# A change to a kernel

A Trainium2 kernel in raw Bass. Each change is traced through the code before it is run; then its result is given, and at the end why.

## The inputs

From the reference program:

~~~python
D_MODEL = 1024
BATCH = 1
SEQ = 256
DEPTH = 2
DEC_BATCH = 1
DEC_SEQ = 256
PAST_LEN = 128
GRID_W = 64
Q_BLOCK = 128
ROPE_THETA = 10000.0
EPS = 1e-6
N_HEADS_A = 8
N_KV_HEADS_A = 2
HEAD_DIM_A = 64
N_HEADS_B = 8
QK_NOPE_DIM = 64
QK_ROPE_DIM = 32
V_DIM_B = 64
Q_LORA = 256
KV_LORA = 128
WIDTH_A = N_HEADS_A * HEAD_DIM_A
WIDTH_B = N_HEADS_B * V_DIM_B
D_MIX = WIDTH_A + WIDTH_B
KV_WIDTH_A = N_KV_HEADS_A * HEAD_DIM_A
D_IN = WIDTH_A + 2 * KV_WIDTH_A + Q_LORA + KV_LORA + QK_ROPE_DIM
D_FF = 2816
CONV_W = 3
N_MOD = 6
kernel_name = "hybrid_gqa_mla_convffn_encoder"
_drawn_inputs = setup_inputs
def setup_inputs(seed: int = 0) -> dict:
    key = jax.random.key(seed)
    ks = jax.random.split(key, 24)
    f32 = jnp.float32
    def nrm(k, shape, scale):
        return jax.random.normal(k, shape, f32) * scale
    def gain(k, shape):
        return 1.0 + 0.02 * jax.random.normal(k, shape, f32)
    return {
        "x_prompt": nrm(ks[0], (BATCH, SEQ, D_MODEL), 1.0),
        "x_sample": nrm(ks[1], (DEC_BATCH, DEC_SEQ, D_MODEL), 1.0),
        "c_prompt": nrm(ks[2], (BATCH, D_MODEL), 1.0),
        "c_sample": nrm(ks[3], (DEC_BATCH, D_MODEL), 1.0),
        "w_ada": nrm(ks[4], (DEPTH, D_MODEL, N_MOD * D_MODEL), 0.02),
        "b_ada": nrm(ks[5], (DEPTH, N_MOD * D_MODEL), 0.01),
        "g_attn": gain(ks[6], (DEPTH, D_MODEL)),
        "w_in": nrm(ks[7], (DEPTH, D_MODEL, D_IN), D_MODEL ** -0.5),
        "g_q_a": gain(ks[8], (DEPTH, HEAD_DIM_A)),
        "g_k_a": gain(ks[9], (DEPTH, HEAD_DIM_A)),
        "g_cq": gain(ks[10], (DEPTH, Q_LORA)),
        "w_uq": nrm(ks[11], (DEPTH, Q_LORA, N_HEADS_B * (QK_NOPE_DIM + QK_ROPE_DIM)), Q_LORA ** -0.5),
        "g_ckv": gain(ks[12], (DEPTH, KV_LORA)),
        "w_ukv": nrm(ks[13], (DEPTH, KV_LORA, N_HEADS_B * (QK_NOPE_DIM + V_DIM_B)), KV_LORA ** -0.5),
        "g_out_a": gain(ks[14], (DEPTH, WIDTH_A)),
        "g_out_b": gain(ks[15], (DEPTH, WIDTH_B)),
        "w_o": nrm(ks[16], (DEPTH, D_MIX, D_MODEL), D_MIX ** -0.5),
        "g_ffn": gain(ks[17], (DEPTH, D_MODEL)),
        "w_up": nrm(ks[18], (DEPTH, D_MODEL, 2 * D_FF), D_MODEL ** -0.5),
        "conv_w": nrm(ks[19], (DEPTH, CONV_W, 2 * D_FF), CONV_W ** -0.5),
        "conv_b": nrm(ks[20], (DEPTH, 2 * D_FF), 0.01),
        "w_down": nrm(ks[21], (DEPTH, D_FF, D_MODEL), D_FF ** -0.5),
        "g_final": gain(ks[22], (D_MODEL,)),
    }
def setup_inputs(seed=0):
    import zlib
    import numpy as np
    out = dict(_drawn_inputs(seed))
    spreads = {}
    factors = {'g_attn': 8.0,
     'g_q_a': 8.0,
     'g_k_a': 8.0,
     'g_cq': 8.0,
     'g_ckv': 6.842,
     'g_out_a': 7.082,
     'g_out_b': 7.209,
     'g_ffn': 5.532,
     'conv_b': 8.0,
     'g_final': 2.821}
    for name, (base, spread) in spreads.items():
        noise = np.random.default_rng([zlib.crc32(name.encode()), seed]).standard_normal(out[name].shape)
        drawn = base * np.exp(spread * noise) if base else spread * noise
        out[name] = __import__('jax').numpy.asarray(drawn.astype(out[name].dtype))
    for name, factor in factors.items():
        out[name] = (out[name] * factor).astype(out[name].dtype)
    return out
~~~

## The kernel

This version passes the check below. Parts that the changes do not touch are left out, as marked.

~~~python
from contextlib import ExitStack
import concourse.bass as bass
import numpy as np
from concourse import mybir
F32 = mybir.dt.float32
F32R = mybir.dt.float32r
ALU = mybir.AluOpType
ACT = mybir.ActivationFunctionType
AX_X = mybir.AxisListType.X
P = 128
D_MODEL = 1024
DEPTH = 2
SEQ = 256
NSEQ = 2
T = NSEQ * SEQ
TT = T // P
KD = D_MODEL // P
# ... lines 18 to 21 left out
HD = 64
# ... lines 23 to 30 left out
N_MOD = 6
# ... lines 32 to 54 left out
    S_UP.append(_at)
    S_DOWN.append(_at + 2 * _n)
    _at += 2 * _n + KD
SLOTS = _at
def width(n):
    s = n % SLOTS
    if KD // 2 <= s < KD:
        return 2 * CHUNKS[1][1]
    if s == S_UQ + 1:
        return SLOT // 2
    return GROUPS[-1] * P if s >= S_DOWN[-1] else SLOT
assert sum(GROUPS) == FT
PC_GATTN = 0
PC_GFFN = PC_GATTN + KD
PC_GOUT = PC_GFFN + KD
PC_GCQ = PC_GOUT + KD
PC_GCKV = PC_GCQ + 2
PC_BADA = PC_GCKV + 1
PC_CW = PC_BADA + N_MOD * KD
PC_CB = PC_CW + 3 * 2 * FT
NPC = PC_CB + 2 * FT
SHIFT_A, SCALE_A, GATE_A, SHIFT_F, SCALE_F, GATE_F = range(N_MOD)
PAIRS = [("a", s, (p, p + 4)) for s in range(NSEQ) for p in range(4)]
PAIRS += [("b", s, (h, h + 1)) for s in range(NSEQ) for h in range(0, HEADS, 2)]
NP = len(PAIRS)
NA = NP // 2
def pair_tile(j):
    group, _, heads = PAIRS[j]
    return heads[0] if group == "a" else KD // 2 + heads[0] // 2
UQ_NOPE = HEADS // 2
UQ_TILES = UQ_NOPE + HEADS // 4
QR_BLOCKS = [(c, x, u) for c in range(2) for x in range(2) for u in range(2)]
N_EVENTS = 3 * KD // 2
SUM_BANK = (6, 6, 4)
GROUP_COLUMNS = (slice(0, T), slice(0, SEQ), slice(SEQ, T))
S_BANK, PT_BANK, QT_BANK, O_BANK = (0, 2), 4, 6, 7
Y_BANKS = ((0, 1), (3, 2))
QK_BLOCKS = [(0, 0, 8), (1, 8, 2)]
ORDER = [(0, SCALE_A), (0, SCALE_F), (0, GATE_A), (0, SHIFT_F), (0, GATE_F),
         (1, SHIFT_A), (1, SCALE_A), (1, GATE_A), (1, SCALE_F), (1, SHIFT_F), (1, GATE_F)]
READY = [(0, SCALE_A), (0, GATE_A), (0, SHIFT_F), (0, SCALE_F)] + ORDER[4:]
ADA_NUMBER = {v: n for n, v in enumerate(READY)}
ADA_RING = 4
STREAMED = (2, 3)
# ... lines 99 to 105 stand in the diff
    if n in STREAMED:
        return K_PE + KD * STREAMED.index(n) + j
    i = DVE_SLOTS.index((n, j))
    return i if i < K_PE else i + N_PE
PC_FIRST = PC_BADA + 2 * KD
HALVED = (4, 5, 6, 7, 8, 10)
def ada_half(n, q):
    return (n + q // 4) % 2
TAIL = KD - 4
N_UPD = TAIL + 2 * (KD - TAIL)
def ada_plan():
    plan = [(("first", k), k // KD, 1) for k in range(KD - 3, KD)]
    plan += [(("in", 1), 6, 2), (("in", 3), S_UQ, 1)]
    plan += [(("stream", i), S_WO - 1, 1) for i in range(N_PE)]
    plan += [(("att", 0), S_WO - 1, 1), (("wo", 0), S_WO, 1)]
    ups = [[1, 1, 1, 2, 1, 1, 1, 1], [1, 2, 1, 2, 1, 2, 1, 1], [2, 2, 1, 1, 0, 0]]
    downs = [[0, 1, 1, 1, 1, 1, 1, 2], [0, 1, 1, 1, 1, 1, 1, 2], [0] * 8]
    for g in range(len(GROUPS)):
        plan += [(("up", g, i), S_UP[g] + 2 * i, n) for i, n in enumerate(ups[g])]
        plan += [(("down", g, m), S_DOWN[g] + m, n) for m, n in enumerate(downs[g])]
    plan = [((0,) + key, at, n) for key, at, n in plan]
    plan += [((1, "in", n), SLOTS + at, takes) for n, at, takes in ((0, 4, 2), (1, 6, 2), (3, S_UQ, 1))]
    plan += [((1, "wo", 0), SLOTS + S_WO, 1)]
    plan += [((1, "up", 0, i), SLOTS + S_UP[0] + 2 * i, 1) for i in range(GROUPS[0])]
    return plan
ADA_PLAN = ada_plan()
ADA_TAKES = {key: n for key, _, n in ADA_PLAN}
ADA_SLOT_AT = [0] * KD + [at for _, at, n in ADA_PLAN for _ in range(n)]
N_ADA = KD * len(ORDER)
assert len(ADA_SLOT_AT) == N_ADA, len(ADA_SLOT_AT)
AHEAD = 2 * RING
def behind(k):
    at = ADA_SLOT_AT[k - ADA_RING]
    if k < KD + ADA_RING:
        return (-1, -1, RING + 1, RING + 2)[k - KD]
    attention = at - at % SLOTS + S_WO - 1
    return min(at + AHEAD, attention + RING + 1) if at <= attention else at + AHEAD
ADA_BEHIND = [behind(k) for k in range(KD, N_ADA)]
ADA_BEHIND = [max(ADA_BEHIND[:k + 1]) for k in range(len(ADA_BEHIND))]
assert ADA_BEHIND[-1] < DEPTH * SLOTS
def plan_banks(L, count):
    use = {}
    def take(key, bank):
        use[key] = (bank, count[bank])
# ... lines 150 to 184 left out
def encoder_kernel(nc, x_t, c_t, c_wide, w_slots, first_slots, ada_slots, params, g_qk, g_fin, tables, q_table, ident_d, y_t):
    ctx = ExitStack()
    with ctx:
        base = [16512]
        def sem(name):
            return ctx.enter_context(nc.semaphore(name))
# ... lines 191 to 207 left out
        c_all = put("c_all", [P, NSEQ, SLOT])
# ... lines 209 to 216 left out
        mod = put("mod", [P, DEPTH, N_MOD, KD, NSEQ])
        cact = put("cact", [P, KD, NSEQ])
# ... lines 219 to 222 left out
        ident = put("ident", [P, P])
# ... lines 224 to 231 left out
        sel_t = put("sel_t", [P, NSEQ])
        part = put("part", [P, 2, KD, NSEQ])
        unread = put("unread", [P, 6 * DEPTH + 1])
        assert base[0] <= nc.sbuf_usable_end, base[0]
        qn = put("qn", [P, HEADS // 2, T], at=at_h)
        qr = put("qr", [P, HEADS // 2, T], at=at_h + 8192)
        kr_t = put("kr_t", [P, T], at=at_h + 16384)
        nmx = put("nmx", [P, NP, 4], at=at_h + 18432)
        rsum = put("rsum", [P, NP, 4], at=at_h + 18688)
        rinv = put("rinv", [P, NP, 4], at=at_h + 18944)
        q_t4 = put("q_t4", [P, 4, SEQ], at=at_h + 20480)
        kn = put("kn", [P, HEADS // 2, T], at=at_h + 24576)
        ga_hi = put("ga_hi", [P, KD // 2, T], F32R, at=at_proj)
        ga_lo = put("ga_lo", [P, KD // 2, T], F32R, at=at_proj + 8192)
        vb = put("vb", [P, TT, HEADS, HD], at=at_act)
        at_att = at_act + 8192
        ct_hi = put("ct_hi", [P, 2, T], F32R, at=at_att)
        ct_lo = put("ct_lo", [P, 2, T], F32R, at=at_att + 4096)
        ct_kv = put("ct_kv", [P, TT, D_IN], F32R, at=at_proj)
        spare_hi = put("spare_hi", [P, SPARE, SLOT], F32R, at=at_att)
        spare_lo = put("spare_lo", [P, SPARE, SLOT], F32R, at=at_att + 8192)
        prob = put("prob", [P, 2, 4, SEQ], at=at_att)
        prob_t = put("prob_t", [P, 2, 2, 2, SEQ], at=at_att + 8192)
        q_t = put("q_t", [P, 2, SEQ], at=at_att + 16384)
        ka_t = put("ka_t", [P, T], at=at_att + 18432)
        ssq_b = put("ssq_b", [P, T], at=at_att + 18432)
        kr_pad = put("kr_pad", [P, TT, 4, ROT], at=at_att + 20480)
        kr_cos = put("kr_cos", [P, TT, ROT], at=at_att + 22528)
        kr_tmp = put("kr_tmp", [P, TT, ROT], at=at_att + 23040)
        o_sq = put("o_sq", [P, 2, SEQ], at=at_att + 22528)
        first_raw = put("first_raw", [P, KD, SLOT], at=at_act)
        xn = put("xn", [P, 4, T], at=at_o)
        first_prod = put("first_prod", [P, SLOT], at=at_o + 8192)
        xg = put("xg", [P, KD, SEQ], at=at_o)
        y_tok = put("y_tok", [P, 2, D_MODEL], at=at_h)
        sq_x = put("sq_x", [P, 2, T], at=at_o + 10240)
        junk = put("junk", [P, 512], at=at_o)
        sq0 = put("sq0", [P, KD, T], at=at_proj)
        sq_qk = put("sq_qk", [P, TT, HEADS * HD], at=at_o)
        rope_tmp = put("rope_tmp", [P, TT, HEADS * HD], at=at_o + 8192)
        q_rot = put("q_rot", [P, 2, 2, T], at=at_o + 8192)
        att_prod = put("att_prod", [P, D_MODEL], at=at_o + 8192)
        sq_k = proj[:, :, C_V:C_V + P]
        c_pad = ada_prod[:, 0:KD * 32].rearrange("p (k c) -> p k c", k=KD)
        sel = sel_t[:]
        scale_bias = part[:, 1].rearrange("p k s -> p (k s)")[:, 0:KD]
# ... lines 278 to 285 stand in the diff
        ps = ctx.enter_context(nc.psum_tensor("ps", [P, 8, 512], F32))
        def qk_stat(r, h0, nh):
            return st_qk[:, r, :].rearrange("p (t h) -> p t h", t=TT)[:, :, h0:h0 + nh]
        cos_a = tab[:, 0, 0:2 * HD].rearrange("p (e d) -> p e d", e=2)
        sin_a = tab[:, 1, 0:2 * HD].rearrange("p (e d) -> p e d", e=2)
        def latent(part, i):
            if i == 2:
                return ct_kv[:, :, part * P:part * P + P]
            return (ct_hi, ct_lo)[part][:, i, :].rearrange("p (t c) -> p t c", t=TT)
        def latent_bank(i):
            return ps[:, LAT_BANK[i], :].rearrange("p (t c) -> p t c", t=TT)
        def cg(L):
            return cg_sg[:, L, 0]
        def sg_t(L):
            return cg_sg[:, L, 1]
        cos_b = tab[:, 0, 2 * HD:].rearrange("p (e d) -> p e d", e=2)
        sin_b = tab[:, 1, 2 * HD:].rearrange("p (e d) -> p e d", e=2)
        c_landed = sem("c_landed")
        first_landed = [sem(f"first_landed{k}") for k in range(KD)]
        columns_full = sem("columns_full")
        columns_taken = sem("columns_taken")
        vector_full = sem("vector_full")
        vector_done = sem("vector_done")
        scale_bias_ready = sem("scale_bias_ready")
        par_first_landed = sem("par_first_landed")
        par_landed = sem("par_landed")
        x_landed = [sem(f"x_landed{q}") for q in range(KD // 2)]
        sq0_ready = sem("sq0_ready")
        sq0_summed = sem("sq0_summed")
        sums0_full = sem("sums0_full")
        c_exp_ready = sem("c_exp_ready")
        c_wide_landed = sem("c_wide_landed")
        ident_landed = sem("ident_landed")
        loaded = sem("loaded")
        tables_landed = sem("tables_landed")
        tables_ready = sem("tables_ready")
        raw_landed = [sem(f"raw_landed{j}") for j in range(RING)]
        raw_free = sem("raw_free")
        first_half_hi = sem("first_half_hi")
        first_half_done = sem("first_half_done")
        last_half_done = sem("last_half_done")
        scale_ready = sem("scale_ready")
        hi_done = sem("hi_done")
        split_done = sem("split_done")
        quarter_done = sem("quarter_done")
        slot_free = sem("slot_free")
        ada_landed = [sem(f"ada_landed{j}") for j in range(4)]
        ada_used = sem("ada_used")
        ada_streamed = sem("ada_streamed")
# ... lines 335 to 340 stand in the diff
        free = [sem(f"bank_free{b}") for b in range(8)]
        const_ready = sem("const_ready")
        ssum_ready = sem("ssum_ready")
        sums_full = sem("sums_full")
        roots_full = sem("roots_full")
        rstd_ready = sem("rstd_ready")
        root_ready = sem("root_ready")
        xn_ready = sem("xn_ready")
        h_hi_ready = sem("h_hi_ready")
        h_ready = sem("h_ready")
        sq_q = sem("sq_q")
        lat_sq = sem("lat_sq")
        lat_ready = sem("lat_ready")
        ct_hi_ready = sem("ct_hi_ready")
        ct_ready = sem("ct_ready")
        qk_sq = sem("qk_sq")
        qk_ms = sem("qk_ms")
        qk_root = sem("qk_root")
        qk_ready = sem("qk_ready")
        kr_ready = sem("kr_ready")
        q_table_landed = sem("q_table_landed")
        krt_ready = sem("krt_ready")
        ka_ready = sem("ka_ready")
        qt_ready = sem("qt_ready")
        q_rot_ready = sem("q_rot_ready")
        qr_landed = sem("qr_landed")
        max_ready = sem("max_ready")
        exp_ready = sem("exp_ready")
        va_ready = sem("va_ready")
        qt_full = sem("qt_full")
        s_full = sem("s_full")
        pt_full = sem("pt_full")
        o_full = sem("o_full")
        o_done = sem("o_done")
        pt_ready = sem("pt_ready")
        rows_scaled = sem("rows_scaled")
        o_summed = sem("o_summed")
        last_sq = sem("last_sq")
        group_sum = sem("group_sum")
        group_root = sem("group_root")
        on_ready = sem("on_ready")
        on_hi_ready = sem("on_hi_ready")
        ot_ready = sem("ot_ready")
        x_upd = sem("x_upd")
# ... lines 385 to 401 left out
        def wait_full(eng, L, key, plus=0):
            eng.wait_ge(full[bank(key)], n_use(L, key) + 1 + plus)
        def wait_free(eng, L, key, plus=0):
# ... lines 405 to 407 left out
        def event(e):
            if e < KD // 2:
                return e, slice(0, T), ga_hi[:, e, :], ga_lo[:, e, :]
            s, p = divmod(e - KD // 2, KD // 2)
# ... lines 412 to 503 left out
        def _(pool):
# ... lines 505 to 559 left out
            for L in range(DEPTH):
# ... lines 561 to 580 left out
                if L == 0:
# ... lines 582 to 584 left out
                    nc.gpsimd.tensor_copy(c_pad[:, :, 0:NSEQ], cact[:])
# ... lines 586 to 589 left out
                def add_squares(j):
# ... lines 591 to 596 left out
                    else:
                        nc.gpsimd.tensor_tensor(o_sq[:, 0, :], o_t[:, k, c], o_t[:, k, c], ALU.mult)
                        nc.gpsimd.drain()
                        nc.gpsimd.tensor_tensor(total, total, o_sq[:, 0, :], ALU.add)
# ... lines 601 to 616 left out
                nc.gpsimd.tensor_tensor(ssum[:, SEQ:T], ssum[:, SEQ:T], sq_x[:, (N_UPD - 1) % 2, SEQ:T], ALU.add)
# ... lines 618 to 629 left out
        def _(pe):
            mm = nc.tensor.matmul
# ... lines 632 to 635 left out
            def product(out, stat, mov, first, last, release=0):
                hh = mm(out, stat[0], mov[0], start=first, stop=False)
                hl = mm(out, stat[0], mov[1], start=False, stop=False)
# ... lines 639 to 642 left out
                return mm(out, stat[1], mov[0], start=False, stop=last)
            def norm_sums(n, s):
                pe.wait_ge(ssum_ready, 2 * (n - 1) + s + 1)
                for t in range(2):
                    last = mm(ps[:, 6 + s, SEQ + t:SEQ + t + 1], ssum[:, (2 * s + t) * P:(2 * s + t + 1) * P], ones[:, 0:1],
                              start=True, stop=True)
                last.then_inc(sums_full, 1)
            def norm_roots(n, s):
                pe.wait_ge(rstd_ready, 2 * (n - 1) + s + 1)
                for t in range(2):
                    last = mm(ps[:, 6 + s, t * P:t * P + P], rstd[:, 2 * s + t:2 * s + t + 1].broadcast_to([P, P]), ident[:],
# ... lines 654 to 664 left out
            def latent_transposes(L, i):
                wait_free(pe, L, ("lat", i))
                for t in range(TT):
                    last = nc.tensor.transpose(ps[:, LAT_BANK[i], t * P:t * P + P], proj[:, t, i * P:i * P + P], ident[:])
# ... lines 669 to 716 left out
            def keep_warm(n, b):
                for _ in range(n):
                    mm(ps[:, b, P:2 * P], ones[:], ones[:], start=True, stop=True)
            pe.wait_ge(const_ready, 1)
            keep_warm(13, 5)
            def columns(j):
# ... lines 723 to 727 left out
                for r in range(2):
                    raw = first_raw[:, j, :] if r == 0 else ada_raw[:, j % 4, :]
                    for g in range(4):
                        last = mm(ps[32 * g:32 * g + 32, b, 0:2 * P], c_pad[:, 4 * r + g, :], raw[:, g * 2 * P:(g + 1) * 2 * P],
                                  start=r == 0, stop=r == 1)
                last.then_inc(columns_full, 1)
            def column_sums(j):
                b = 4 + j % 2
                pe.wait_ge(columns_taken, j + 1)
                for f in range(2):
                    at = 2 * P + f * NSEQ
                    last = mm(ps[:, b, at:at + NSEQ], part_sb(j)[:, f * P:f * P + P], sel, start=True, stop=True)
                last.then_inc(vector_full, 1)
            def x_sums(q):
                pe.wait_ge(sq0_summed, q + 1)
                for g in range(4):
                    last = mm(ps[32 * g:32 * g + 32, 6, 0:T], ones[:, 0:32], sq0[:, 2 * q, :], start=q == 0,
# ... lines 745 to 756 left out
            for L in range(DEPTH):
# ... lines 758 to 786 left out
                for s in range(NSEQ if L > 0 else 0):
# ... lines 788 to 829 left out
                def key_transposes():
                    wait_free(pe, L, "kat")
                    pe.wait_ge(qk_ready, len(QK_BLOCKS) * (L + 1))
                    for t in range(TT):
                        last = nc.tensor.transpose(ps[:, bank("kat"), t * P:t * P + P], proj[:, t, C_K:C_K + P], ident[:])
# ... lines 835 to 837 left out
                    for t in range(TT):
                        last = nc.tensor.transpose(ps[:, bank("krt"), t * P:t * P + P],
                                                   kr_pad[:, t].rearrange("p r d -> p (r d)"), ident[:])
                    last.then_inc(full[bank("krt")], 1)
                def fill(j):
                    pe.wait_ge(qt_ready, NA * L + j)
# ... lines 844 to 848 left out
                    for r in range(FILLS[L]):
                        _, s, heads = PAIRS[j + r]
                        for q in range(2):
                            last = nc.tensor.transpose(ps[:, QT_BANK, r * SEQ + q * P:r * SEQ + q * P + P],
                                                       proj[:, 2 * s + q, C_Q + heads[0] * P:C_Q + heads[0] * P + P], ident[:])
# ... lines 854 to 886 left out
                def scores(j):
                    group, s, heads = PAIRS[j]
                    c = slice(s * SEQ, (s + 1) * SEQ)
                    if group == "a":
                        pe.wait_ge(qt_ready, NA * L + j + 1)
# ... lines 892 to 901 left out
                    if j == NA:
                        pe.wait_ge(krt_ready, L + 1)
                        pe.wait_ge(qr_landed, 16 * len(QR_BLOCKS) * (L + 1))
                    for q in range(2):
# ... lines 906 to 911 left out
                        for n, (st, mv) in enumerate(parts):
                            for u in range(2):
                                r = slice(64 * u, 64 * u + 64)
                                last = mm(ps[:, S_BANK[j % 2] + u, q * SEQ:(q + 1) * SEQ], st[r], mv[r], start=n == 0,
                                          stop=n == len(parts) - 1)
                    last.then_inc(s_full, 1)
                def prob_transposes(j):
# ... lines 919 to 923 left out
                    for u in range(2):
                        for q in range(2):
                            for k in range(2):
                                last = nc.tensor.transpose(ps[:, PT_BANK + u, k * SEQ + q * P:k * SEQ + q * P + P],
                                                           prob[:, j % 2, 2 * u + q, k * P:k * P + P], ident[:])
                                if j == 0 and u + q + k == 0:
                                    last.then_inc(slot_free, 1)
                    last.then_inc(pt_full, 1)
                def outputs(j):
                    group, s, heads = PAIRS[j]
                    if j == 0:
                        pe.wait_ge(va_ready, 2 * L + 2)
                        pe.wait_ge(free[O_BANK], n_use(L, ("key", 3)) + 1)
                    pe.wait_ge(o_done, NP * L + j)
                    if L == 0 and j < 4 * len(STREAMED):
                        stream_select(j)
                    pe.wait_ge(pt_ready, NP * L + j + 1)
                    for k in range(2):
                        for u in range(2):
                            v = va[:, 2 * s + k, u, :] if group == "a" else vb[:, 2 * s + k, heads[u], :]
                            last = mm(ps[64 * u:64 * u + 64, O_BANK, 0:SEQ], v, prob_t[:, j % 2, u, k, :],
                                      start=(k == 0), stop=(k == 1))
                    last.then_inc(o_full, 1)
                def group_sums(n):
                    pe.wait_ge(o_summed, (NP - 1) * L + (NA, NA + 4, NP - 1)[n])
                    if n == 0:
                        pe.wait_ge(qt_ready, NA * (L + 1))
                        pe.wait_ge(part_taken, 4 * len(STREAMED))
                    elif n == 1:
                        pe.wait_ge(on_ready, N_EVENTS * L + KD // 2)
                    else:
                        pe.wait_ge(last_sq, L + 1)
                    total = ssum if n == 0 else ssq_b
                    movs = [total[:, GROUP_COLUMNS[n]]] + ([o_sq[:, 1, :]] if n == 2 else [])
                    for i, mov in enumerate(movs):
                        for g in range(4):
                            last = mm(sum_view(n)[32 * g:32 * g + 32, :], ones[:, 0:32], mov, start=i == 0, stop=i == len(movs) - 1)
                    last.then_inc(group_sum, 1)
                def stream_products(h):
                    if h == 0:
                        pe.wait_ge(c_padded, 2)
                    if h + 2 < NA:
                        pe.wait_ge(qt_ready, h + 3)
                    pe.wait_ge(part_taken, h)
                    for r in range(2):
                        k = K_PE + 2 * h + r
                        pe.wait_ge(ada_landed[k % 4], 16 * (k // 4 + 1))
                        for g in range(4):
                            last = mm(ps[32 * g:32 * g + 32, QT_BANK, 0:SEQ], c_pad[:, 4 * r + g, :],
                                      ada_raw[:, k % 4, g * SEQ:(g + 1) * SEQ], start=r == 0, stop=r == 1)
# ... lines 974 to 983 stand in the diff
                for i in range(NP + 3):
                    if i < NP:
                        scores(i)
                    if i + 1 < NA and (i + 1) % FILLS[L] == 0:
                        fill(i + 1)
                    if i == 0:
                        expand_values(2)
                        expand_values(3)
                        expand_keys(0)
                    if i == 1:
                        expand_keys(1)
                        expand_keys(2)
                    if i == 2:
                        expand_keys(3)
                    if i == NP:
                        out_part(L, 0, (0,))
                    if i == NP + 1:
                        out_part(L, 0, (1,))
                        group_sums(1)
                    if 0 <= i - 2 < NP:
                        prob_transposes(i - 2)
                    if 0 <= i - 3:
                        outputs(i - 3) if i < NP + 2 else None
                    if L == 0 and 0 <= i - 1 < 4 * len(STREAMED):
                        stream_products(i - 1)
                    if i == NA + 3:
                        group_sums(0)
                out_part(L, 0, (2, 3))
                outputs(NP - 1)
                out_part(L, 1, range(KD // 2))
                group_sums(2)
                out_part(L, 2, range(KD // 2))
                out_part(L, 3, range(KD // 2))
                for m in range(TAIL):
                    out_part(L, m, range(KD // 2, KD), int(m > 0))
                norm_tail(2 * L + 1, lambda m, s, release: half_out(L, m, s, release))
                for g, n in enumerate(GROUPS):
                    peeled = 0
                    if g == 0:
                        peeled = 1
                        def up_part(s, i, half, k, release):
                            c = slice(s * SEQ, (s + 1) * SEQ)
                            key = ("up", 0, i, half)
                            j = (L * SLOTS + S_UP[0] + 2 * i + half) % RING
# ... lines 1028 to 1074 left out
            def token_tiles(k):
                pe.wait_ge(xg_ready, k + 1)
                for t in range(2):
                    last = nc.tensor.transpose(ps[:, Y_BANKS[t][k // 4], k % 4 * P:k % 4 * P + P], xg[:, k, t * P:t * P + P], ident[:])
# ... lines 1079 to 1085 left out
            for t in range(2):
                mm(ps[:, 7, SEQ + t:SEQ + t + 1], ssum[:, (2 + t) * P:(3 + t) * P], ones[:, 0:1], start=True, stop=False)
                if t == 0:
                    pe.wait_ge(sq_ready, N_UPD * 2 * DEPTH)
                last = mm(ps[:, 7, SEQ + t:SEQ + t + 1], sq_x[:, (N_UPD - 1) % 2, (2 + t) * P:(3 + t) * P], ones[:, 0:1],
# ... lines 1091 to 1094 left out
        def _(act):
# ... lines 1096 to 1105 left out
            def make_h(n, s, k0, k1):
                L, half = divmod(n, 2)
# ... lines 1108 to 1111 left out
                for k in range(k0, k1):
                    act.wait_ge(xn_ready, 16 * n + 8 * s + k + 1)
                    A(h_hi[:, k, c], xn[:, k % 4, c], ACT.Identity, bias=mod[:, L, sh, k, s:s + 1]).then_inc(h_hi_ready, 1)
            def square(n, e):
# ... lines 1116 to 1119 left out
                if e >= TAIL:
                    s, m = divmod(e - TAIL, KD - TAIL)
# ... lines 1122 to 1182 left out
            act.dma_start(ident[:], ident_d).then_inc(ident_landed, 16)
# ... lines 1184 to 1191 left out
            def take_columns(j):
                act.wait_ge(columns_full, j + 1)
                nc.scalar.copy(part_sb(j), ps[:, 4 + j % 2, 0:2 * P]).then_inc(columns_taken, 1)
            def take_vectors(j):
                at = 2 * P
                act.wait_ge(vector_full, j + 1)
                A(mod[:, 0, SCALE_A, j, :], ps[:, 4 + j % 2, at + NSEQ:at + 2 * NSEQ], ACT.Identity,
                  bias=scale_bias[:, j:j + 1], scale=par[:, 0, PC_GATTN + j:PC_GATTN + j + 1]).then_inc(scale_ready, 1)
                A(mod[:, 0, SHIFT_A, j, :], ps[:, 4 + j % 2, at:at + NSEQ], ACT.Identity,
# ... lines 1201 to 1203 left out
            def first_hi(k):
                for s in range(NSEQ):
                    c = slice(s * SEQ, (s + 1) * SEQ)
                    act.wait_ge(xn_ready, 2 * k + s + 1)
                    A(h_hi[:, k, c], xn[:, k % 4, c], ACT.Identity,
                      bias=mod[:, 0, SHIFT_A, k, s:s + 1]).then_inc(h_hi_ready, 1)
# ... lines 1210 to 1250 left out
            for L in range(DEPTH):
# ... lines 1252 to 1327 left out
                def copy_outputs(j):
                    _, s, _ = PAIRS[j]
                    act.wait_ge(o_full, NP * L + j + 1)
                    nc.scalar.copy(o_t[:, pair_tile(j), s * SEQ:(s + 1) * SEQ], ps[:, O_BANK, 0:SEQ]).then_inc(o_done, 1)
                def take_part(h):
                    act.wait_ge(ada_streamed, 2 * (h + 1))
                    if h >= 3:
                        act.wait_ge(stream_full, h - 2)
                    nc.scalar.copy(part_sb(h), ps[:, QT_BANK, 0:SEQ]).then_inc(part_taken, 1)
                take_values(0)
                take_values(1)
                for i in range(NP + 2):
                    if i == 0:
                        take_values(2)
                    if i == NA + 4:
# ... lines 1343 to 1354 left out
                    if L == 0 and i != 2 and 0 <= i - 1 < 4 * len(STREAMED):
# ... lines 1356 to 1360 left out
                    if (L > 0 and 0 <= i - 3 < NA) or i - 3 == ACT_OUTPUT:
# ... lines 1362 to 1366 left out
                    if NA + 5 <= i <= NP:
                        output_hi(L, i - NA - 5)
# ... lines 1369 to 1420 left out
        def _(dve):
# ... lines 1422 to 1430 left out
            def ada_part(n, j, s, out):
# ... lines 1432 to 1434 left out
                V.scalar_tensor_tensor(out=out[:], in0=ada_raw[:, j % 4, :], scalar=1.0, in1=c_all[:, s, :],
                                       op0=ALU.mult, op1=ALU.mult, accum_out=mod[:, L, v, j, s:s + 1])
                V.drain()
                if s == NSEQ - 1:
                    dve.sem_inc(ada_used, 1)
                    if j == KD - 1:
                        finish(L, v, mod[:, L, v, :, :])
# ... lines 1442 to 1448 left out
            def ada_slot(n, j, out=ada_prod):
                for s in range(NSEQ):
                    ada_part(n, j, s, out)
            c_half = [None]
            def silu_to_psum(half):
                for s in range(NSEQ):
# ... lines 1455 to 1457 left out
            def ada_half_slot(n, q):
# ... lines 1459 to 1463 left out
                for t in range(2):
                    for s in range(NSEQ):
# ... lines 1466 to 1471 left out
                if q == KD - 1:
                    V.tensor_tensor(mod[:, L, v, :, :], part[:, 0], part[:, 1], ALU.add)
                    V.drain()
                    finish(L, v, mod[:, L, v, :, :])
            def finish(L, v, total):
                m = mod[:, L, v, :, :]
                bias = par[:, L, PC_BADA + v * KD:PC_BADA + (v + 1) * KD]
                V.tensor_tensor(m, total, bias.rearrange("p (k o) -> p k o", o=1).broadcast_to([P, KD, NSEQ]), ALU.add)
                V.drain()
                if v in (SCALE_A, SCALE_F):
                    g0 = PC_GATTN if v == SCALE_A else PC_GFFN
                    V.tensor_scalar(m, m, 1.0, None, ALU.add)
                    V.drain()
                    V.tensor_tensor(m, m, par[:, L, g0:g0 + KD].rearrange("p (k o) -> p k o", o=1).broadcast_to(
                        [P, KD, NSEQ]), ALU.mult)
                    V.drain()
                dve.sem_inc(mod_ready, 1)
# ... lines 1489 to 1491 left out
            def scaled(n, s, k):
                L, half = divmod(n, 2)
# ... lines 1494 to 1496 left out
                V.scalar_tensor_tensor(out=xn[:, k % 4, c], in0=x[:, k, c],
                                       scalar=mod[:, L, (SCALE_A, SCALE_F)[half], k, s:s + 1],
                                       in1=ps[:, 6 + s, 0:SEQ], op0=ALU.mult, op1=ALU.mult).then_inc(xn_ready, 1)
            def residual(n, s, k):
                L, half = divmod(n, 2)
                c = slice(s * SEQ, (s + 1) * SEQ)
                dve.wait_ge(h_hi_ready, 16 * n + 8 * s + k + 1)
                V.scalar_tensor_tensor(out=h_lo[:, k, c], in0=xn[:, k % 4, c],
                                       scalar=mod[:, L, (SHIFT_A, SHIFT_F)[half], k, s:s + 1],
                                       in1=h_hi[:, k, c].bitcast(F32), op0=ALU.add, op1=ALU.subtract).then_inc(h_ready, 1)
# ... lines 1507 to 1512 left out
            def norm(n, key, half_key, gate, between):
                L = (n - 1) // 2
                def update(e):
                    s, m = divmod(e - TAIL, KD - TAIL)
# ... lines 1517 to 1584 left out
            def add_square(n, e):
# ... lines 1586 to 1590 left out
                V.tensor_tensor(ssum[:, c], ssum[:, c], sq_x[:, e % 2, c], ALU.add)
                V.drain()
                dve.sem_inc(sq_q, 1)
            def update_half(L, key, m, v, s):
                wait_full(dve, L, key)
                c = slice(s * SEQ, (s + 1) * SEQ)
                V.scalar_tensor_tensor(out=x[:, m, c], in0=ps[:, bank(key), c], scalar=mod[:, L, v, m, s:s + 1],
                                       in1=x[:, m, c], op0=ALU.mult, op1=ALU.add)
# ... lines 1599 to 1601 left out
            def update_x(L, key, k, v, plus=0, done=True):
                wait_full(dve, L, key, plus)
                for s in range(NSEQ):
                    c = slice(s * SEQ, (s + 1) * SEQ)
                    if type(k) is int:
                        xs, gate = x[:, k, c], mod[:, L, v, k, s:s + 1]
                    else:
                        xs, gate = x[:, bass.ds(k, 1), c], mod[:, L, v, bass.ds(k, 1), s]
                    V.scalar_tensor_tensor(out=xs, in0=ps[:, bank(key), c], scalar=gate, in1=xs,
                                           op0=ALU.mult, op1=ALU.add)
# ... lines 1612 to 1616 left out
            def add_x(q):
                dve.wait_ge(sq0_ready, q + 1)
                V.tensor_tensor(sq0[:, 2 * q, :], sq0[:, 2 * q, :], sq0[:, 2 * q + 1, :], ALU.add)
# ... lines 1620 to 1623 left out
            V.tensor_scalar(part[:, 0], part[:, 0], 1.0, None, ALU.add)
# ... lines 1625 to 1629 left out
            V.tensor_copy(c_pad[:, :, 0:NSEQ], cact[:])
# ... lines 1631 to 1634 left out
            V.tensor_reduce(out=sel, in_=ident[:].rearrange("p (j c) -> p c j", j=4)[:, 0:NSEQ, :], op=ALU.add, axis=AX_X)
# ... lines 1636 to 1639 left out
            V.tensor_scalar(scale_bias, par[:, 0, PC_BADA + SCALE_A * KD:PC_BADA + (SCALE_A + 1) * KD], 1.0, None, ALU.add)
# ... lines 1641 to 1647 left out
            for k in range(KD):
                dve.wait_ge(scale_ready, k + 1)
                for s in range(NSEQ):
# ... lines 1651 to 1653 left out
                    V.scalar_tensor_tensor(out=xn[:, k % 4, c], in0=x[:, k, c], scalar=mod[:, 0, SCALE_A, k, s:s + 1],
                                           in1=ps[:, 6, c], op0=ALU.mult, op1=ALU.mult).then_inc(xn_ready, 1)
                for s in range(NSEQ):
                    c = slice(s * SEQ, (s + 1) * SEQ)
                    dve.wait_ge(h_hi_ready, 2 * k + s + 1)
                    V.scalar_tensor_tensor(out=h_lo[:, k, c], in0=xn[:, k % 4, c], scalar=mod[:, 0, SHIFT_A, k, s:s + 1],
                                           in1=h_hi[:, k, c].bitcast(F32), op0=ALU.add,
                                           op1=ALU.subtract).then_inc(h_ready, 1)
                if k == KD - 3:
                    dve.wait_ge(c_all_ready, NSEQ)
# ... lines 1664 to 1666 left out
            for L in range(DEPTH):
# ... lines 1668 to 1680 left out
                def rotate(b):
# ... lines 1682 to 1697 left out
                    V.tensor_reduce(out=qk_stat(0, h0, nh),
                                    in_=(sq_qk[:] if b == 0 else sq_k).rearrange("p t (h d) -> p t h d", d=HD),
                                    op=ALU.add, axis=AX_X)
                    V.drain()
                    dve.sem_inc(qk_ms, 1)
                    for t in range(TT):
                        V.tensor_tensor(head_tile(b, t), head_tile(b, t), rope_tmp[:, t, 0:nh * HD], ALU.add)
# ... lines 1705 to 1739 left out
                                    ALU.mult)
                V.drain()
                for t in range(TT):
                    dve.sem_inc(free[4 + t], 1)
                def twice(ap):
                    return ap.rearrange("p t (o d) -> p t o d", o=1).broadcast_to([P, TT, 2, ap.shape[-1]])
                V.tensor_tensor(kr_pad[:, :, 0::2, :], twice(kr_cos[:]), twice(kr_tmp[:]), ALU.add)
                for f in range(2):
                    V.tensor_tensor(kr_pad[:, :, 1::2, f * ROT // 2:(f + 1) * ROT // 2], twice(rot_view(kr_cos[:], 1 - f)),
                                    twice(rot_view(kr_tmp[:], 1 - f)), ALU.add)
                V.drain()
                dve.sem_inc(kr_ready, 1)
                ada_at(L, ("in", 2))
                for i in range(2):
                    latent_lo(i)
                rotate(1)
                scale_heads(1)
                for b in range(2):
                    dve.sem_inc(free[b], 1)
                ada_at(L, ("in", 3))
                latent_lo(2)
                if L == 0:
                    dve.wait_ge(q_table_landed, 16)
                def halves(ap):
                    return ap.rearrange("p (s t) -> p s t", s=NSEQ)
                def take_fill(j):
                    n = FILLS[L]
                    dve.wait_ge(qt_full, NA * L + j + n)
                    if j >= 2 * n:
                        dve.wait_ge(s_full, NP * L + j - n)
                    if L == 0:
                        V.tensor_copy(q_t[:, j % 2, :], ps[:, QT_BANK, 0:SEQ])
                    else:
                        V.tensor_copy(q_t4[:, j % 4:j % 4 + 2, :].rearrange("p r c -> p (r c)"), ps[:, QT_BANK, 0:T])
                    V.drain()
                    dve.sem_inc(qt_ready, n)
                take_fill(0)
                for a in range(HEADS // 4):
                    key = ("uq", UQ_NOPE + a)
                    wait_full(dve, L, key)
                    for c in range(2):
                        V.tensor_tensor(halves(q_rot[:, c, a, :]), halves(ps[:, bank(key), :]),
                                        tq[:, c:c + 1, :].broadcast_to([P, NSEQ, SEQ]), ALU.mult)
# ... lines 1783 to 1792 stand in the diff
                    V.tensor_reduce(out=nmx[:, j, :], in_=ps[:, b:b + 2, :].rearrange("p u (q k) -> p (u q) k", q=2),
                                    op=ALU.max, axis=AX_X, negate=True).then_inc(max_ready, 1)
                def take_values(t):
                    key = ("val", t)
                    wait_full(dve, L, key)
                    V.tensor_copy(vb[:, t].rearrange("p h d -> p (h d)"), ps[:, bank(key), :])
                    V.drain()
                    dve.sem_inc(free[bank(key)], 1)
                def take_keys(p):
                    key = ("key", p)
                    wait_full(dve, L, key)
                    V.tensor_copy(kn[:, p, :], ps[:, bank(key), :])
                    V.drain()
                    dve.sem_inc(free[bank(key)], 1)
                def scale_rows(j):
                    dve.wait_ge(exp_ready, 4 * (NP * L + j + 1))
                    V.reciprocal(rinv[:, j, :], rsum[:, j, :])
                    V.drain()
                    V.tensor_tensor(prob[:, j % 2], prob[:, j % 2],
                                    rinv[:, j, :].rearrange("p (c o) -> p c o", o=1).broadcast_to([P, 4, SEQ]),
                                    ALU.mult).then_inc(rows_scaled, 1)
                def take_outputs(j):
                    _, s, _ = PAIRS[j]
                    k, c = pair_tile(j), slice(s * SEQ, (s + 1) * SEQ)
                    o = ps[:, O_BANK, 0:SEQ]
# ... lines 1818 to 1825 stand in the diff
                for i in range(NP + 1):
                    if i < NP:
                        maxima(i)
                    if i + 1 < NA and (i + 1) % FILLS[L] == 0:
                        take_fill(i + 1)
                    if i == 0:
                        take_values(3)
                    if i == 0 and L > 0:
                        take_keys(0)
                    if i == 1 and L == 0:
                        take_keys(1)
                    if i >= 1:
# ... lines 1838 to 1843 stand in the diff
                        n, j = DVE_SLOTS[taken[0]]
                        dve.wait_ge(qr_landed, 16 * len(QR_BLOCKS))
                        ada_part(n, j, i - NA, att_prod)
                        taken[0] += ADA_TAKES[(L, "att", 0)] * (i - NA + 1) // NSEQ
                    if NA + 4 <= i < NP:
                        output_scaled(L, i - NA - 4)
                    if i == NP - 2:
                        output_lo(L, 0)
                    if i == NP - 1:
                        output_lo(L, 1)
                    if i == NP:
                        output_lo(L, 2)
                        output_lo(L, 3)
                take_outputs(NP - 2)
                for e in range(KD // 2, KD):
                    output_scaled(L, e)
                take_outputs(NP - 1)
                for e in range(KD // 2, KD):
                    output_lo(L, e)
                for e in range(KD, N_EVENTS):
                    output_scaled(L, e)
                for e in range(KD, N_EVENTS):
                    output_lo(L, e)
                V.memset(ssum[:], 0.0)
                V.drain()
                norm(2 * L + 1, lambda m: ("wo", m), lambda i: ("wo_half", i), GATE_A, lambda m: ada_at(L, ("wo", m)))
                c_half[0] = None
                for g, n in enumerate(GROUPS):
                    first = sum(GROUPS[:g])
                    def tile(i, quad):
                        e = i % 2
                        at = 4 * quad + (first + i)
                        for half in range(2):
                            key = ("up", g, i, half)
                            b = bank(key)
                            dve.wait_ge(mid_tap, 8 * quad + (2 * (L * FT + first + i) + half + 1))
                            for tap, (dst, src) in ((0, (1, 0)), (2, (0, 1))):
                                u3 = u_sb[:, e, half, :].rearrange("p (s t) -> p s t", s=2)
                                p3 = ps[:, b, :].rearrange("p (s t) -> p s t", s=2)
                                V.scalar_tensor_tensor(
                                    out=u3[:, :, dst:dst + SEQ - 1], in0=p3[:, :, src:src + SEQ - 1],
                                    scalar=par[:, L, bass.ds(at + (PC_CW + tap * 2 * FT + half * FT), 1)],
                                    in1=u3[:, :, dst:dst + SEQ - 1], op0=ALU.mult, op1=ALU.add)
                                V.drain()
# ... lines 1888 to 1909 left out
def _tables():
    out = []
    for d in (HD, ROT):
# ... lines 1913 to 1918 left out
        axis = 2 if d == HD else 1
        cos = np.stack([c, c], axis).reshape(2, P, d).transpose(1, 0, 2).reshape(P, 2 * d)
        sin = np.stack([-s, s], axis).reshape(2, P, d).transpose(1, 0, 2).reshape(P, 2 * d)
# ... lines 1922 to 1930 left out
def _pack(inp):
# ... lines 1932 to 1935 left out
    c_t = cs.reshape(NSEQ, KD, P).transpose(2, 1, 0)
# ... lines 1937 to 1947 left out
    for n in STREAMED:
# ... lines 1949 to 1966 left out
        at = S_IN + S_CHUNK[c]
# ... lines 1968 to 1993 left out
    ins = {
        "x_t": x_t, "c_t": c_t, "c_wide": np.broadcast_to(cs, (P, NSEQ, D_MODEL)), "w_slots": slots.reshape(DEPTH * SLOTS, P, SLOT),
        "first_slots": first_tiles[0], "ada_slots": ada,
        "params": np.concatenate(par, -1), "g_qk": np.broadcast_to(gqk, (P, *gqk.shape)),
        "g_fin": _columns(f["g_final"], KD), "tables": _tables(), "q_table": _query_table(), "ident": np.eye(P, dtype=np.float32),
    }
    return {k: np.ascontiguousarray(v) for k, v in ins.items()}
def kernel(**inputs):
# ... lines 2002 to 2006 left out
    y = nc.dram_tensor("y_t", (P, NSEQ, KD, SEQ), F32, kind="ExternalOutput").ap()
# ... lines 2008 to 2013 left out
~~~

## The check

Each version is built for the chip and then run in the instruction-level simulator with its race detector on. The run must end, and the outputs must be finite and agree with the reference within bounds. A version can fail by a data race, a semaphore race, a deadlock, NaN or inf, wrong values, a read of memory that it has not written, or a refusal by the build. The simulator fills memory that was never written with NaN and refuses most reads of bytes that still belong to an earlier tile.

## Change 1, to the kernel above

~~~diff
--- before.py
+++ after.py
@@ -99,7 +99,6 @@
 FILLS = (1, 2)
 ACT_OUTPUT = NA + 2
 N_PE = KD * len(STREAMED)
-STREAM_ENDS = [4 * a + 3 for a in range(len(STREAMED))]
 DVE_SLOTS = [(n, j) for n in range(len(ORDER)) if n not in STREAMED for j in range(KD)]
 K_PE = 2 * KD - 2
 def stream(n, j):
@@ -278,8 +277,6 @@
         def part_sb(h):
             at = KD * 32 + h % 3 * SEQ
             return ada_prod[:, at:at + SEQ]
-        def stream_sums(a):
-            return ps[:, O_BANK, SEQ + a * KD * NSEQ:SEQ + (a + 1) * KD * NSEQ]
         u_sb = put("u_sb", [P, 2, 2, T], at=at_proj)
         sil = put("sil", [P, 2, T], at=at_proj + 8192)
         af = put("af", [P, 2, T], at=at_proj + 12288)
@@ -335,6 +332,7 @@
         c_padded = sem("c_padded")
         part_taken = sem("part_taken")
         stream_full = sem("stream_full")
+        stream_taken = sem("stream_taken")
         mod_ready = sem("mod_ready")
         c_all_ready = sem("c_all_ready")
         full = [sem(f"bank_full{b}") for b in range(8)]
@@ -974,10 +972,11 @@
                         last.then_inc(ada_streamed, 1)
                 def stream_select(h):
                     pe.wait_ge(part_taken, h + 1)
+                    if h > 0:
+                        pe.wait_ge(stream_taken, h)
                     for f in range(2):
-                        at = h % 4 * 2 * NSEQ + f * NSEQ
-                        last = mm(stream_sums(h // 4)[:, at:at + NSEQ], part_sb(h)[:, f * P:f * P + P], sel, start=True,
-                                  stop=True)
+                        last = nc.tensor.transpose(ps[:, O_BANK, SEQ + f * P:SEQ + f * P + P], part_sb(h)[:, f * P:f * P + P],
+                                                   ident[:])
                     last.then_inc(stream_full, 1)
                 expand_values(0)
                 expand_values(1)
@@ -1783,10 +1782,17 @@
                     V.drain()
                     dve.sem_inc(free[bank(key)], 1)
                     dve.sem_inc(q_rot_ready, 1)
-                def take_stream(a):
-                    dve.wait_ge(stream_full, 4 * (a + 1))
+                def take_stream(h):
+                    a, at = divmod(2 * h, KD)
                     L, v = ORDER[STREAMED[a]]
-                    finish(L, v, stream_sums(a).rearrange("p (k s) -> p k s", s=NSEQ))
+                    dve.wait_ge(stream_full, h + 1)
+                    V.tensor_reduce(out=mod[:, L, v, at:at + 2, :],
+                                    in_=ps[:, O_BANK, SEQ:2 * SEQ].rearrange("p (f g c) -> p f c g", f=2, g=4)[:, :, 0:NSEQ, :],
+                                    op=ALU.add, axis=AX_X)
+                    V.drain()
+                    dve.sem_inc(stream_taken, 1)
+                    if at + 2 == KD:
+                        finish(L, v, mod[:, L, v, :, :])
                 def maxima(j):
                     b = S_BANK[j % 2]
                     dve.wait_ge(s_full, NP * L + j + 1)
@@ -1818,8 +1824,8 @@
                     dve.wait_ge(o_full, NP * L + j + 1)
                     V.tensor_copy(o_t[:, k, c], o)
                     V.drain()
-                    if L == 0 and j in STREAM_ENDS:
-                        take_stream(STREAM_ENDS.index(j))
+                    if L == 0 and j + 1 < NA:
+                        take_stream(j + 1)
                     dve.sem_inc(o_done, 1)
                     if j == NP - 1:
                         V.tensor_tensor(o_sq[:, 1, :], o_t[:, k, c], o_t[:, k, c], ALU.mult).then_inc(last_sq, 1)
@@ -1838,6 +1844,7 @@
                         scale_rows(i - 1)
                     if i == 2 and L == 0:
                         take_keys(3)
+                        take_stream(0)
                     if i >= 3 and (L == 0 or i - 3 >= NA) and i - 3 != ACT_OUTPUT:
                         take_outputs(i - 3)
                     if L == 0 and NA <= i < NA + NSEQ:
~~~

### Trace

1. The diff, hunk by hunk.
 a. `STREAM_ENDS` is removed.
 b. `stream_sums`, a view of `O_BANK` (bank 7) from column SEQ, is removed.
 c. Semaphore `stream_taken` is added.
 d. `stream_select(h)` on PE gains a wait on `stream_taken`. It now writes two 128-column transposes to bank 7, columns 256 to 511, in place of two 2-column products with `sel`.
 e. `take_stream` on DVE becomes per h: it waits `stream_full` at h + 1, reduces bank 7 into `mod`, increments `stream_taken`, and calls `finish` at the end of each vector.
 f. `take_outputs(j)` calls `take_stream(j + 1)` for L = 0 and j + 1 < NA, before `dve.sem_inc(o_done, 1)`.
 g. The DVE loop calls `take_stream(0)` at i = 2, after `take_keys(3)`.

2. Shapes of the new reduction. `part_sb(h)` is [128, 256], and row 32g + c holds group g's partial sum for sample c. Transpose f writes 128 columns at 256 + 128f, so the two fill 256 to 511, exactly the rest of a 512-column bank. The view `"p (f g c) -> p f c g"` with f = 2, g = 4 gives c = 32. The slice `0:NSEQ` leaves [P, 2, 2, 4], and summing X leaves [P, 2, 2]. The output `mod[:, L, v, at:at + 2, :]` is [P, 2, 2].

3. Does the index match the old placement? `divmod(2 * h, KD)` gives h = 0: a = 0, at = 0; h = 3: a = 0, at = 6; h = 4: a = 1, at = 0; h = 7: a = 1, at = 6. The old column `h % 4 * 2 * NSEQ + f * NSEQ` is tile 2(h % 4) + f, sample minor, which is the same. `finish` runs at h = 3 and h = 7, in place on `mod`, after `V.drain()`. The arithmetic is sound.

4. Operand legality. The transpose is fp32 in and fp32 out, with `ident` [P, P], in the form that `fill` uses. DVE has one PSUM input and an SBUF output, which the Trainium skill's PSUM page allows. An fp32 transpose sets written bits, but no accumulating group is open in bank 7 when `stream_select` runs: in `outputs` it comes before the `start=(k == 0)` products. No wrong accumulation arises here.

5. Does every wait have its increment? PE side, in `outputs(j)`, in this order:
 `pe.wait_ge(o_done, NP * L + j)`
 `if L == 0 and j < 4 * len(STREAMED): stream_select(j)`
 `pe.wait_ge(pt_ready, NP * L + j + 1)`
 the products, then `o_full`.
 DVE side, in `take_outputs(j)`: wait `o_full` at j + 1, copy, `take_stream(j + 1)`, then `o_done`.
 First trip, j = 0, L = 0: `o_done` >= 0 passes. `stream_select(0)` needs `part_taken` >= 1 and does not wait for `stream_taken`. `stream_full` becomes 1. The products run and `o_full` becomes 1.

6. DVE at i = 2: `take_stream(0)` waits `stream_full` >= 1. Does DVE standing here stop PE from reaching `outputs(0)`? PE reaches it at i = 3, after `scores(3)` and `prob_transposes(1)`. `scale_rows(1)` runs at DVE i = 2 before `take_stream(0)`, so the rows for pair 1 are already being scaled. `maxima(3)` comes later, but `scores(3)` uses bank pair 2, last read on DVE by `maxima(1)`, already issued. `fill(3)` at PE i = 2 needs `qt_ready` >= 3, given by `take_fill(2)` at DVE i = 1. `stream_products(1)` at PE i = 2 needs `qt_ready` >= 4, from `take_fill(3)` at DVE i = 2, before `scale_rows(1)`. On the printed lines the first trip goes through; some waits of `scores` and `prob_transposes` are left out.

7. Second trip. At DVE i = 3, `take_outputs(0)` waits `o_full` >= 1, which is met. It copies, then calls `take_stream(1)`, since 0 + 1 < 8, and this waits `stream_full` >= 2. Who makes the second increment? `stream_select(1)`, called from `outputs(1)` at PE i = 4, behind `pe.wait_ge(o_done, 1)`. Who raises `o_done` to 1? The line after `take_stream(1)` in `take_outputs(0)`. The other printed increment of `o_done` is ACT's `copy_outputs`, which at L = 0 runs only for `ACT_OUTPUT` = NA + 2 = 10 and waits `o_full` >= 11. Can `stream_full` reach 2 another way? Only `stream_select` increments it, and its printed call is that one. PE waits for `o_done` = 1 while DVE waits for `stream_full` = 2: a closed circle.

8. Could that circle be escaped by timing? Both queues take their waits in program order and no other printed line raises either count, so it closes on every schedule. In the earlier code, `take_stream(0)` ran in `take_outputs(3)` and waited for `stream_full` 4, already supplied by `outputs(3)`; the new call asks for one trip more than PE has run. A middle trip j = 4 would ask for 6 with 5 supplied. The last call, j = 6, would ask for 8 with 7 supplied.

9. A second place: bank 7 during `take_stream(0)`. The DVE reduction reads columns 256 to 511 after `stream_full` = 1, while PE goes on to the products of `outputs(0)` in columns 0 to 255. Between them PE waits only for `pt_ready` >= 1. The printed DVE loop has no `pt_ready` increment, so nothing shown places those products after the reduction. The bytes are disjoint, but the Trainium skill's PSUM page says that a TensorE write and a VectorE read of one bank and quadrant collide even at disjoint columns. For h > 0 the call sits before `o_done`, after `o_full`, so only h = 0 is exposed.

10. `part_sb` rotation. `take_part(h)` for h >= 3 waits `stream_full` >= h - 2, which is satisfied after `stream_select(h - 3)` has read the buffer. This is unaffected by the new reader, which reads PSUM.

11. Weighing. The arithmetic holds. Bank 7 has a possible overlap at h = 0 that depends on whether the two accesses meet in time and on bank-level detection. The circle between `o_done` = 1 and `stream_full` = 2 is certain on every schedule. The forecast is a hang in layer 0's attention, with the bank conflict as the rival outcome if it is reported earlier.

Verdict before the run: it deadlocks (chance of passing: 2 in 100).

### Result

The version failed with a data race.

~~~text
PsumBankConflict: PSUM bank conflict (core 0): DVE READ(ps) and the earlier PE WRITE(ps) both use PSUM bank 7, partitions 0-31, and nothing orders them: the earlier instruction is PE instruction #551 and engine DVE is only synchronized with PE instructions through #548.
Prior Instruction I-2253 :  PE Matmult out=[dt.float32@ps_set+3584:[[4096, 64], [1, 256]]] in=[dt.float32@prob_t_99_set+256:[[2048, 128], [1, 256]], dt.float32@va_77_set+128:[[512, 128], [1, 64]]] start_tensor_calc=False stop_tensor_calc=True tile_size=(128, 64) tile_position=(0, 0) 
Current Instruction I-9228 : DVE TensorReduce wait:S[stream_full]>=1 out=[dt.float32@mod_65_set+32:[[192, 128], [1, 4]]] in=[dt.float32@ps_set+3840:[[4096, 128], [128, 2], [1, 2], [32, 4]]] op=AluOpType.add axis=AxisListType.X 
~~~

## Trying a fix

Step 9: the `TensorReduce` after `stream_full` >= 1 is unordered against PE #551, an `outputs(0)` product in bank 7; DVE knows PE through #548. The products need to wait for `stream_taken`. Step 7's circle needs `take_stream(h)` before its own `o_full` wait, not trip h + 1's.

~~~diff
--- before.py
+++ after.py
@@ -973,10 +973,9 @@
                 def stream_select(h):
                     pe.wait_ge(part_taken, h + 1)
-                    if h > 0:
-                        pe.wait_ge(stream_taken, h)
                     for f in range(2):
                         last = nc.tensor.transpose(ps[:, O_BANK, SEQ + f * P:SEQ + f * P + P], part_sb(h)[:, f * P:f * P + P],
                                                    ident[:])
                     last.then_inc(stream_full, 1)
+                    pe.wait_ge(stream_taken, h + 1)
                 expand_values(0)
                 expand_values(1)
@@ -1822,9 +1821,9 @@
                     k, c = pair_tile(j), slice(s * SEQ, (s + 1) * SEQ)
                     o = ps[:, O_BANK, 0:SEQ]
+                    if L == 0 and j < 4 * len(STREAMED):
+                        take_stream(j)
                     dve.wait_ge(o_full, NP * L + j + 1)
                     V.tensor_copy(o_t[:, k, c], o)
                     V.drain()
-                    if L == 0 and j + 1 < NA:
-                        take_stream(j + 1)
                     dve.sem_inc(o_done, 1)
                     if j == NP - 1:
@@ -1845,5 +1844,4 @@
                     if i == 2 and L == 0:
                         take_keys(3)
-                        take_stream(0)
                     if i >= 3 and (L == 0 or i - 3 >= NA) and i - 3 != ACT_OUTPUT:
                         take_outputs(i - 3)
~~~

Each trip becomes transposes, reduction, products, copy, with `stream_full`, `stream_taken`, `o_full` and `o_done` between them, so bank 7 has one user at a time. PE now stands in `outputs(h)` until DVE reaches `take_outputs(h)`; the printed scores and fills that DVE needs first are issued earlier on PE. The left-out ACT waits are the remaining risk of a circle, a small one. The eight calls still end vectors at h = 3 and 7. Chance of passing: 90 in 100.

The patched version passed the check.

The run confirms that the patched version passes; the version was not run on a chip. By the printed lines the patch cures both faults: `take_stream(h)` reads before the products and needs only its own trip. No run tested any of the three hunks alone. Given up are the reduction one trip ahead and PE's freedom to start the products while DVE reduces. The try's two uses of "need" are too strong: with `take_stream(h)` between trip h's `o_full` wait and its `o_done`, the printed lines order bank 7 without `stream_taken` and also avoid the circle.

## Why change 1 failed

The deciding rule is order on one PSUM bank and partition range, not shared bytes: a VectorE read needs a semaphore path to each TensorE write there, before or after it. Before the change, `take_stream` ran between the `o_full` wait and `o_done`, which gave that path.

A chip can be harmed: the Trainium skill's PSUM page says such accesses raise an error and mostly return wrong data when they coincide.

The trace in hindsight. Step 9 found the reported pair. The error is the ranking: step 11 calls it "a possible overlap at h = 0 that depends on whether the two accesses meet in time". It assumed, without support, that the check needs a coincidence in time. The check names a race detector, and the message objects because "nothing orders them".

Program order showed which fault comes first: `take_stream(0)` stands at DVE `i == 2`, while the circle of step 7 starts in `take_outputs(0)` at `i == 3`. Being certain on every schedule does not make a later fault come first.

Step 7's circle still holds on the printed lines, but the run stopped earlier, so no run showed the deadlock. The patched version lacks it: `take_stream(j)` needs `stream_full` j + 1, and `stream_select(j)` supplies that behind `o_done` j, which the trip before has already given.

To carry over. When a read of a PSUM bank moves to an earlier wait, check that semaphores still order it against the TensorE writes to that bank's other columns on the same partitions, whether the reader or the writer does the waiting. When two faults are found, rank them by which the program reaches first.
